# A change to a kernel

A Trainium2 kernel in raw Bass. Each change is traced through the code before it is run; then its result is given, and at the end why.

## The inputs

From the reference program:

~~~python
D_MODEL = 1024
BATCH = 1
SEQ = 1024
DEPTH = 1
DEC_BATCH = 1
DEC_SEQ = 64
PAST_LEN = 256
CHUNK = 64
N_META = 16
EPS = 1e-6
MLA_HEADS = 8
Q_LORA_RANK = 256
KV_LORA_RANK = 128
QK_NOPE_DIM = 64
ROPE_DIM = 32
V_HEAD_DIM = 64
ROPE_THETA = 10000.0
MLA_WIDTH = MLA_HEADS * V_HEAD_DIM
SM_SCALE = (QK_NOPE_DIM + ROPE_DIM) ** -0.5
Q_BLOCK = 128
HG_HEADS = 4
HG_KEY_DIM = 128
HG_VAL_DIM = 128
HG_KEY_WIDTH = HG_HEADS * HG_KEY_DIM
HG_WIDTH = HG_HEADS * HG_VAL_DIM
HG_BLOCK = 16
MIX_WIDTH = MLA_WIDTH + HG_WIDTH
IN_SPLITS = (Q_LORA_RANK, KV_LORA_RANK, ROPE_DIM, HG_KEY_WIDTH, HG_KEY_WIDTH, HG_WIDTH, HG_WIDTH)
IN_WIDTH = sum(IN_SPLITS)
N_GROUPS = 4
EXPERTS_PER_GROUP = 4
N_EXPERTS = N_GROUPS * EXPERTS_PER_GROUP
TOP_K = 2
EXPERT_FF = 256
kernel_name = 'hymba_mla_hgrn2_hmoe_stream'
~~~

The reference program's inputs, by name, type and shape:

~~~text
x_prompt: float32 [1, 1024, 1024]
x_sample: float32 [1, 64, 1024]
cache_ckv: float32 [1, 1, 256, 128]
cache_krope: float32 [1, 1, 256, 32]
state_hgrn: float32 [1, 1, 4, 128, 128]
meta_tokens: float32 [16, 1024]
attn_norm: float32 [1, 1024]
w_in: float32 [1, 1024, 2464]
q_norm: float32 [1, 256]
kv_norm: float32 [1, 128]
w_uq: float32 [1, 256, 8, 96]
w_uk: float32 [1, 128, 8, 64]
w_uv: float32 [1, 128, 8, 64]
hg_lb_logits: float32 [2, 512]
hg_gnorm: float32 [1, 128]
w_o: float32 [1, 1024, 1024]
ffn_norm: float32 [1, 1024]
w_router_group: float32 [1, 1024, 4]
b_router_group: float32 [1, 4]
w_router_expert: float32 [1, 1024, 16]
b_router_expert: float32 [1, 16]
w1: float32 [1, 16, 1024, 256]
w3: float32 [1, 16, 1024, 256]
w2: float32 [1, 16, 256, 1024]
final_norm: float32 [1024]
~~~

## The kernel

This version passes the check below. Parts that the changes do not touch are left out, as marked.

~~~python
from contextlib import ExitStack
import concourse.bass as bass
from concourse import mybir
F32 = mybir.dt.float32
F32R = mybir.dt.float32r
I32 = mybir.dt.int32
BF16 = mybir.dt.bfloat16
ALU = mybir.AluOpType
ACT = mybir.ActivationFunctionType
AX = mybir.AxisListType
P = 128
D = 1024
KC = D // P
NT = 9
LAST = 8
SAMPLE, META = 64, 16
ROWS = [P] * 8 + [SAMPLE + META]
T = 8 * P + SAMPLE + META
# ... lines 19 to 29 left out
NG, EG, NE, FF = 4, 4, 16, 256
PAST = 256
KB = NT + PAST // P
MOE_ROWS = [P] * 8 + [SAMPLE]
SLOT_TILES = (2 * sum(MOE_ROWS) - NE) // P + NE
SLOTS = SLOT_TILES * P
# ... lines 36 to 38 left out
Z_STAGE = 6
# ... lines 40 to 49 left out
C_VALID = C_IOTA + SLOT_TILES
C_TOK = C_VALID + NT
C_HALF = C_TOK + NT
C_END = C_HALF + NT * 4
# ... lines 54 to 84 left out
def hybrid_layer(nc, x_prompt, x_sample, cache_ckv, cache_krope, state_hgrn, meta_tokens, attn_norm, w_in, q_norm,
# ... lines 86 to 90 left out
    parts_floats = KC * T + 2 * KC * 512
    with nc.sbuf_tensor("arena", [P, arena_floats], F32) as arena:
        pass
    below_floats = arena_floats - 2 * parts_floats
    below = ctx.enter_context(nc.sbuf_tensor("below", [P, below_floats], F32))
    high = ctx.enter_context(nc.sbuf_tensor("high", [P, parts_floats], F32R))
    low = ctx.enter_context(nc.sbuf_tensor("low", [P, parts_floats], F32R))
    ps = ctx.enter_context(nc.psum_tensor("ps", [P, 8, 512], F32))
    class Region:
        def __init__(self, base, of=arena, floats=arena_floats):
            self.at, self.of, self.floats = base, of, floats
        def take(self, *dims):
            n = 1
            for d in dims:
                n *= d
            a = self.of[:, self.at:self.at + n]
            self.at += n
            assert self.at <= self.floats, self.at
            if len(dims) == 2:
                a = a.rearrange("p (a b) -> p a b", a=dims[0])
            if len(dims) == 3:
                a = a.rearrange("p (a b c) -> p a b c", a=dims[0], b=dims[1])
            return a
    def sem(name):
        return ctx.enter_context(nc.semaphore(name))
    keep = Region(0)
    tab = keep.take(C_END)
# ... lines 118 to 143 left out
    hi, lo = Region(0, high, parts_floats), Region(0, low, parts_floats)
    x_hi, x_lo = hi.take(KC, T), lo.take(KC, T)
    lead_at = hi.at + KC * 512
    w_hi, w_lo = ([q.take(KC, 512) for _ in range(2)] for q in (hi, lo))
    r = Region(below_floats + lead_at)
    xs = r.take(2, D)
    x_junk = r.take(D)
    assert r.at <= below_floats + parts_floats
    r = Region(below_floats + parts_floats + lead_at)
    x_row = r.take(X_RING, D)
    assert r.at <= arena_floats
    r = Region(hg_base)
# ... lines 156 to 163 left out
    assert r.at <= z_base
    r = Region(z_base)
# ... lines 166 to 168 left out
    hn_row = r.take(D)
    assert r.at <= keep.at
    r = Region(keep.at)
# ... lines 172 to 179 left out
    k_t = r.take(MH, T + PAST)
# ... lines 181 to 184 left out
    wo = r.take(KC, D)
# ... lines 186 to 188 left out
    fn_b = r.take(D)
# ... lines 190 to 192 left out
    p_base = r.at
    p_rows = r.take(3, D)
    p_t = r.take(2, 4, P)
    p_end = r.at
# ... lines 197 to 200 left out
    h_base = r.at
    h_row = r.take(2, D)
    h_stat = r.take(2, 2)
    r = Region(p_base)
    ckv_t = r.take(T + PAST)
    wuk = r.take(MH * NOPE)
    wuv = r.take(MH * VD)
    cache = r.take(2, CR + RD)
    m8 = r.take(P)
    assert r.at <= p_end
    r = Region(hg_base)
# ... lines 212 to 228 stand in the diff
    seg = spread.take(NE * NT)
    xg = r.take(2, D)
    act_h = r.take(FF)
    g_row = r.take(FF)
    y_row = r.take(2, D)
    assert spread.at <= r.at <= below_floats
    hi, lo = Region(0, high, parts_floats), Region(0, low, parts_floats)
# ... lines 236 to 257 stand in the diff
        eng.drain().then_inc(phase_end, 1)
        eng.wait_ge(phase_end, 4 * (n + 1))
    s_tab = sem("s_tab")
    s_tab0 = sem("s_tab0")
# ... lines 262 to 285 left out
    for g, (kind, _, _) in enumerate(GROUPS):
# ... lines 287 to 290 left out
    Z_FIRST = [next(n for n, z in enumerate(Z_OUT) if z[1] == g) for g in range(len(GROUPS))] + [len(Z_OUT)]
    ZN = T // 3
    Z_RING = 6
    Z_SLOT = {}
    for n, z in enumerate(Z_OUT):
# ... lines 296 to 381 left out
    held = None
    for st in STEPS:
        if st[0] == "score" and st[2] >= 2:
            held = st
            continue
        STEPS_ACT.append(st)
        if st[0] == "attn" and held:
            STEPS_ACT.append(held)
            held = None
# ... lines 391 to 443 left out
    s_h1st = sem("s_h1st")
# ... lines 445 to 469 left out
    def evacuate(eng, who, st):
        kind, i, hd = st
        t = ORDER[i] if i < NT else 0
        R = ROWS[t]
        cp = (lambda o, a: eng.activation(o, a, ACT.Copy)) if who == "act" else eng.tensor_copy
        keys = [k for k in (st + (g,) for g in range(2)) if k in PT_GROUP]
        for key in keys:
# ... lines 477 to 483 left out
            if kind == "kb":
# ... lines 485 to 488 left out
                cp(k_t[64:96, :, c:c + n], src[64:96, 3, 0:n].unsqueeze(1).to_broadcast([32, MH, n])).then_inc(rel, 1)
# ... lines 490 to 495 left out
            elif kind in ("wot", "hnt"):
                if kind == "wot":
                    eng.wait_ge(s_kv_out, 16 * 6)
                dst = mix_t if kind == "wot" else hn_t
                cp(dst[:, 4 * half:4 * half + 4, 0:R], src[:, :, 0:R]).then_inc(rel, 1)
            else:
# ... lines 502 to 506 left out
                else:
# ... lines 508 to 510 left out
                    if len(full) < len(bl):
                        ins = cp(p_t[0:SAMPLE, ip % 2, len(full), 0:R], src[0:SAMPLE, len(full), 0:R])
                    ins.then_inc(rel, 1)
    def attention_loads(sp):
# ... lines 515 to 532 left out
        for slot in range(Z_STAGE):
            sp.wait_ge(s_stage[slot], 16 * len(range(slot, len(Z_SLOT), Z_STAGE)))
# ... lines 535 to 543 left out
        sp.dma_start(br_b[:, 0:NG], b_router_group[0:1, :].to_broadcast([P, NG])).then_inc(s_br, 16)
        sp.dma_start(br_b[:, NG:], b_router_expert[0:1, :].to_broadcast([P, NE])).then_inc(s_br, 16)
        sp.dma_start(fn_b, ffn_norm[0:1, :].to_broadcast([P, D])).then_inc(s_fn, 16)
        load_fq(1)
        sp.wait_ge(s_kv_out, 16 * 6)
        def load_residual(i):
            t = ORDER[i]
            if t < 8:
                sp.dma_start(h_row[:, i % 2, :], x_prompt[0, t * P:(t + 1) * P, :]).then_inc(s_xres[i % 2], 32)
            else:
                sp.dma_start(h_row[0:SAMPLE, i % 2, :], x_sample[0]).then_inc(s_xres[i % 2], 16)
# ... lines 555 to 560 stand in the diff
        load_fq(2)
        for i in range(NT):
            t, R = ORDER[i], ROWS[ORDER[i]]
            if i + 2 < NT:
# ... lines 565 to 570 left out
            sp.dma_start(h1_dram[t * P:t * P + R, :], h_row[0:R, i % 2, :]).then_inc(s_h1st, 16)
            sp.wait_ge(s_hn, i + 1)
            sp.dma_start(hn_dram[t * P:t * P + R, :], hn_row[0:R, :]).then_inc(s_hnst, 16)
            if i + 2 < NT:
                sp.wait_ge(s_h1st, 16 * (i + 1))
# ... lines 576 to 579 left out
    def attention_pool(pool, rsqrt_mean):
        pool.memset(fc[:, :, SAMPLE + META:P], 1.0).then_inc(s_pad, 1)
        pool.memset(qc[:, :, SAMPLE + META:P], 0.0).then_inc(s_pad, 1)
        for st in STEPS:
            kind, i, _ = st
            if st == ("score", 0, 0):
                pool.wait_ge(s_wr, 32)
                pool.wait_ge(s_fnc, 16)
                pool.tensor_tensor(wr, wr, fn_c.unsqueeze(2).to_broadcast([P, KC, NG + NE]), ALU.mult).then_inc(s_wrn, 1)
# ... lines 589 to 591 left out
            if kind == "sq":
                R = ROWS[ORDER[i]]
                rsqrt_mean(h_stat[0:R, i % 2, 1:2], h_stat[0:R, i % 2, 0:1], D, s_hsq, s_hrs, i + 1)
    def attention_act(act):
        for st in STEPS_ACT:
# ... lines 597 to 601 left out
            if st in S_JOB:
# ... lines 603 to 612 left out
                if kind == "ho":
# ... lines 614 to 619 left out
                    for hh in range(HH):
                        ins = act.activation(o_sq[0:R, hh, :], o_row[0:R, hh, :], ACT.Square,
# ... lines 622 to 834 left out
    def rotate(dve, link, tm, x1, x2, cos, sin, o1, o2, done):
# ... lines 836 to 840 left out
        dve.tensor_tensor(o2, tm[2], tm[3], ALU.add).then_inc(done, 1)
    def latents_dve(dve, link):
# ... lines 843 to 846 left out
        dve.tensor_tensor(cq, cq, qn_b.unsqueeze(1).to_broadcast([P, NT, QR]), ALU.mult).then_inc(s_zn, 1)
        link(dve.tensor_tensor(ck, ck, z_sq[:, 1, :].unsqueeze(2).to_broadcast([P, NT, CR]), ALU.mult))
        dve.tensor_tensor(ck, ck, kvn_b.unsqueeze(1).to_broadcast([P, NT, CR]), ALU.mult).then_inc(s_zn, 1)
# ... lines 850 to 854 left out
    def attention_dve(dve, link):
# ... lines 856 to 864 left out
        for st in STEPS:
# ... lines 866 to 915 left out
            if st in S_JOB:
# ... lines 917 to 940 left out
                if kind == "vm":
                    dve.wait_ge(s_sps2, k + 1)
                    dve.tensor_tensor(v_meta, ps[:, bank, :], tab[:, C_BD:C_BD + HW], ALU.mult).then_inc(rel, 1)
                if kind == "kn" and i == 0 and hd == 2:
                    pt_wait_done(dve, ("kb", LAST, 0, 0))
                    dve.tensor_copy(m8.rearrange("p (h m) -> p h m", h=MH),
                                    ckv_t[:, MCOL:MCOL + META].unsqueeze(1).to_broadcast([P, MH, META])
                                    ).then_inc(s_m8, 1)
                if kind == "q":
                    s_wait_read(dve, st)
                    sm3 = [a[0:R, t, :].unsqueeze(1).to_broadcast([R, MH, 16]) for a in (c3, s3)]
                    q1, q2 = q_row[0:R, :, NOPE:NOPE + 16], q_row[0:R, :, NOPE + 16:QD]
                    rope(q1, q2, sm3[0], sm3[1], q1, q2, MH, R, s_qrope)
                if kind == "score":
                    a = i * MH + hd
                    w = main_width(t)
                    if hd == 0:
# ... lines 958 to 963 left out
                        if t == LAST:
                            link(dve.memset(meta_row[0:SAMPLE], NEG))
                        dve.tensor_reduce(sm_stat[0:R, 1, :], meta_row[0:R], AX.X, ALU.max)
                    dve.wait_ge(s_sps2, k + 1)
                    S = ps[:, bank:bank + 2, :].rearrange("p a b -> p (a b)")
                    if t == LAST:
                        link(dve.memset(S[SAMPLE:R, 0:w], NEG))
                    else:
                        link(dve.memset(S[0:64, w - 64:w], NEG))
                    link(dve.tensor_reduce(sm_stat[0:R, 0, hd:hd + 1], S[0:R, 0:w], AX.X, ALU.max))
                    dve.tensor_scalar(nbias[0:R, i % 2, hd:hd + 1], sm_stat[0:R, 0, hd:hd + 1],
                                      sm_stat[0:R, 1, hd:hd + 1], -SCALE, ALU.max, ALU.mult).then_inc(s_nb, 1)
                if kind == "wo":
                    dve.wait_ge(s_sps2, k + 1)
                    dve.wait_ge(s_xres[i % 2], 32 * (i // 2 + 1))
                    w = D // WO_PARTS
                    part = h_row[0:R, i % 2, hd * w:(hd + 1) * w]
                    dve.tensor_tensor(part, part, ps[0:R, bank, 0:w], ALU.add).then_inc(rel, 1)
                if kind == "rt":
# ... lines 983 to 985 left out
                    dve.scalar_tensor_tensor(out=logits[0:R, t, :], in0=ps[0:R, bank, 0:NG + NE],
                                             scalar=h_stat[0:R, i % 2, 1:2], in1=br_b[0:R, :], op0=ALU.mult,
                                             op1=ALU.add).then_inc(rel, 1)
            if kind == "mpv":
                mrow = meta_row[0:R]
                dve.wait_ge(s_nb, (i + 1) * MH)
                dve.scalar_tensor_tensor(out=pm_row[0:R], in0=mrow, scalar=SCALE,
                                         in1=nbias[0:R, i % 2, :].unsqueeze(2).to_broadcast([R, MH, META]),
                                         op0=ALU.mult, op1=ALU.add).then_inc(s_dm, 1)
                dve.wait_ge(s_pm, i + 1)
                s_wait_read(dve, ("score", i, MH - 1))
                link(dve.tensor_reduce(sm_stat[0:R, 3, :], pm_row[0:R], AX.X, ALU.add))
                link(dve.tensor_tensor(sm_stat[0:R, 3, :], sm_stat[0:R, 3, :], sm_stat[0:R, 2, :], ALU.add))
# ... lines 999 to 1001 left out
                dve.tensor_tensor(mix_row[0:R, :].rearrange("p (h v) -> p h v", h=MH),
                                  ps[0:R, 6, :].rearrange("p (h v) -> p h v", h=MH),
                                  sm_stat[0:R, 4, :].unsqueeze(2).to_broadcast([R, MH, VD]), ALU.mult
# ... lines 1005 to 1008 left out
                dve.scalar_tensor_tensor(out=hn_row[0:R], in0=h_row[0:R, i % 2, :], scalar=h_stat[0:R, i % 2, 1:2],
                                         in1=fn_b[0:R, :], op0=ALU.mult, op1=ALU.mult).then_inc(s_hn, 1)
    s_rexp_in = sem("s_rexp_in")
# ... lines 1012 to 1018 stand in the diff
    s_onehot = sem("s_onehot")
    s_toki = sem("s_toki")
    s_w13in = [sem(f"s_w13in{i}") for i in range(4)]
# ... lines 1022 to 1027 left out
    s_yst = [sem(f"s_yst{i}") for i in range(2)]
# ... lines 1029 to 1033 left out
    s_mg = sem("s_mg")
    s_mgt = sem("s_mgt")
    s_mga = sem("s_mga")
    s_mgv = sem("s_mgv")
    s_my = sem("s_my")
# ... lines 1039 to 1051 stand in the diff
        return len(range(j, SLOT_TILES, UN))
    def expert_turns(eng, body):
        turns = SLOT_TILES // UN - 1
        assert SLOT_TILES % UN == 0
# ... lines 1056 to 1063 left out
    def is_zero(s):
        return isinstance(s, int) and s == 0
    def chunk(w, c):
        return w[:, 2 * c:2 * c + 2, :]
    def expert(eng, s):
        e = eng.value_load(expert_of[0:1, bass.ds(s, 1)], min_val=0, max_val=NE - 1)
        if is_zero(s):
            return e, None
        return e, e != eng.value_load(expert_of[0:1, bass.ds(s - 1, 1)], min_val=0, max_val=NE - 1)
    def moe_loads(sp):
        sp.wait_ge(s_etab, 1)
        def body(it, j, first, last):
            s = it * UN + j
            e, new = expert(sp, s)
            rows13 = [w[0, bass.ds(e, 1)].rearrange("e (c p) f -> p (e c) f", p=P) for w in (w1, w3)]
            for c in range(WC):
                if not is_zero(s):
                    split = sp.to_reg(WC * (s - 1) + c + 1)
                    if c == 0:
                        sp.wait_ge(s_etab, 1)
                    sp.wait_ge(s_w13lo, split)
# ... lines 1085 to 1122 stand in the diff
        def gather(s):
            if s >= UN:
                pool.wait_ge(s_mx, s - UN + 1)
# ... lines 1126 to 1131 stand in the diff
                if s:
                    pool.wait_ge(s_w2lo, 2 * s + c - 1)
                pool.dma_start(w2_in[:, c], w2[0, bass.ds(e, 1), c * P:(c + 1) * P].rearrange("e p n -> p (e n)"),
                               cond=new).then_inc(s_w2in[c], 16)
# ... lines 1136 to 1138 left out
        for s in range(SLOT_TILES):
            for c in range(2):
                pool.wait_ge(s_w2hi, 2 * s + c + 1)
                pool.tensor_tensor(w2_lo[s % UN][:, c], w2_in[:, c], w2_hi[s % UN][:, c].bitcast(F32),
                                   ALU.subtract).then_inc(s_w2lo, 1)
            if s + 1 < SLOT_TILES:
# ... lines 1145 to 1168 stand in the diff
        def split_weights(s, j):
            for c in range(WC):
                act.wait_ge(s_w13in[c], 32 * (s + 1))
                if c == 0 and not (isinstance(s, int) and s < UN):
# ... lines 1173 to 1181 left out
        def y_half(s, j):
            act.wait_ge(s_my, s + 1)
            return act.activation(y_row[:, j, 0:512], ps[:, 6, :], ACT.Copy).then_inc(s_mya, 1)
        def split_second(s, j):
            if not (isinstance(s, int) and s < UN):
# ... lines 1187 to 1193 left out
        def body(it, j, first, last):
# ... lines 1195 to 1199 left out
            if not start:
                act.wait_ge(s_mg, s)
            act.activation(act_h, ps[:, 3 + j, 0:FF], ACT.Silu).then_inc(s_ms, 1)
# ... lines 1203 to 1214 left out
                split_second(s + 1, (j + 1) % UN)
        expert_turns(act, body)
        free_last(act)
        y_half(SLOT_TILES - 1, (SLOT_TILES - 1) % UN)
# ... lines 1219 to 1228 stand in the diff
        if j == 0:
            if isinstance(it, int) and it < 2:
                return
            n = it - 1
        else:
            n = it
        eng.wait_ge(s_yst[pj], n * 16)
    def free_last(eng):
        s = SLOT_TILES - 1
        eng.wait_ge(s_yst[s % UN], s // UN * 16)
    def moe_pe(pe):
        pe.wait_ge(s_cnt, 1)
        pe.matmul(ps[:, 0, 0:NT * NE], tab[:, C_TRI:C_TRI + P], rt[:, 15, :], start=True, stop=True)
        pe.matmul(ps[:, 1, 0:NT * NE], ones, rt[:, 15, :], start=True, stop=True).then_inc(s_rank, 1)
        pe.matmul(ps[:, 3, 0:P], ones, tab[:, C_TRI:C_TRI + P], start=True, stop=True).then_inc(s_col, 1)
        for k in range(2):
            for t in range(NT):
                n = k * NT + t
                if t == 0:
                    pe.wait_ge(s_onehot, 3 + k)
# ... lines 1249 to 1254 stand in the diff
            pe.matmul(out, x_hi, w_lo, start=False, stop=False)
            return pe.matmul(out, x_lo, w_hi, start=False, stop=stop)
        def turn(s, it, j):
            pe.wait_ge(s_xg[j], 16 * (it + 1))
# ... lines 1259 to 1264 left out
        def down(s, j):
# ... lines 1266 to 1269 left out
            if not is_zero(s):
                pe.wait_ge(s_mya, s)
                pe.wait_ge(s_myv, s)
# ... lines 1273 to 1280 left out
        def body(it, j, first, last):
            s = it * UN + j
            start = first and j == 0
            if not first:
                pe.wait_ge(s_mg, s - UN + 1)
# ... lines 1286 to 1299 left out
            pe.wait_ge(s_mg, s + 1)
# ... lines 1301 to 1303 left out
            for c in range(2):
                ins = pe.transpose(ps[:, 2, c * P:(c + 1) * P], g_row[:, c * P:(c + 1) * P], ident)
            ins.then_inc(s_mgt, 1)
        expert_turns(pe, body)
        down(SLOT_TILES - 1, (SLOT_TILES - 1) % UN)
        end_phase(pe, 2)
    def moe_dve(dve, link):
        row = lambda k: rt[:, k, :]
        v9 = lambda k, n: rt[:, k, 0:NT * n].rearrange("p (t n) -> p t n", t=NT)
        col = lambda k: rt[:, k, 0:NT]
        w4 = tab[:, C_W4:C_W4 + 4].unsqueeze(1).to_broadcast([P, NT, 4])
        def bc(x, n):
            return x.unsqueeze(2).to_broadcast([P, NT, n])
        def first_max(x, m, oh, tmp, tmp1):
            link(dve.tensor_reduce(m, x, AX.X, ALU.max))
            link(dve.tensor_tensor(tmp, x, bc(m, 4), ALU.is_equal))
            link(dve.tensor_tensor(tmp, tmp, w4, ALU.mult))
            link(dve.tensor_reduce(tmp1, tmp, AX.X, ALU.max))
# ... lines 1322 to 1327 left out
        t16 = rt[:, 10, :].rearrange("p (t g j) -> p t g j", t=NT, g=NG)
        link(dve.tensor_tensor(t16, le.rearrange("p t (g j) -> p t g j", g=NG),
                               oh_g.unsqueeze(3).to_broadcast([P, NT, NG, EG]), ALU.mult))
        link(dve.tensor_reduce(sel, t16.rearrange("p t g j -> p t j g"), AX.X, ALU.add))
        first_max(sel, m_1, oh_1, tmp, t1)
        link(dve.scalar_tensor_tensor(out=sel, in0=oh_1, scalar=-3e38, in1=sel, op0=ALU.mult, op1=ALU.add))
        first_max(sel, m_2, oh_2, tmp, t1)
        oh_b = v9(9, 4)
        link(dve.tensor_tensor(oh_g, oh_g, bc(tab[:, C_VALID:C_VALID + NT], 4), ALU.mult))
        link(dve.tensor_tensor(oh_b, oh_1, oh_2, ALU.add))
        def expert_row(k, oh, order="p (t g j) -> p t g j"):
            return dve.tensor_tensor(rt[:, k, :].rearrange(order, t=NT, g=NG),
                                     oh_g.unsqueeze(3).to_broadcast([P, NT, NG, EG]),
                                     oh.unsqueeze(2).to_broadcast([P, NT, NG, EG]), ALU.mult)
        expert_row(15, oh_b, "p (g j t) -> p t g j").then_inc(s_cnt, 1)
        link(dve.tensor_tensor(rt[:, 8, 0:36].rearrange("p (t n) -> p t n", t=NT), lg, bc(m_g, 4), ALU.subtract))
        dve.tensor_tensor(rt[:, 8, 36:45], m_2, m_1, ALU.subtract).then_inc(s_rexp_in, 1)
        expert_row(13, oh_1)
        link(expert_row(14, oh_2))
        dve.wait_ge(s_rexp, 1)
        link(dve.tensor_reduce(t1, rt[:, 8, 0:36].rearrange("p (t n) -> p t n", t=NT), AX.X, ALU.add))
        link(dve.reciprocal(t1, t1))
        link(dve.tensor_scalar(col(11), rt[:, 8, 36:45], 1.0, None, ALU.add))
# ... lines 1351 to 1356 stand in the diff
        incl_t = rt[:, 16, :].rearrange("p (e t) -> p e t", e=NE)
        link(dve.tensor_tensor_scan(rt[:, 16, :], seg,
                                    ps[:, 1, 0:NT * NE], 0.0, ALU.mult, ALU.add))
        count = incl_t[:, :, NT - 1]
        tiles, incl, offs, zero = (rt[:, 17, k * NE:(k + 1) * NE] for k in range(1, 5))
        dve.memset(zero, 0.0)
        over = rt[:, 18, :].rearrange("p (e k) -> p e k", e=NE)
        link(dve.tensor_tensor(over, count.unsqueeze(2).to_broadcast([P, NE, 9]),
                               tab[:, C_THR:C_THR + 9].unsqueeze(1).to_broadcast([P, NE, 9]), ALU.is_gt))
        link(dve.tensor_reduce(tiles, over, AX.X, ALU.add))
        link(dve.tensor_tensor_scan(incl, tiles, zero, 0.0, ALU.add, ALU.add))
        dve.tensor_tensor(places, incl_t.rearrange("p e t -> p t e"),
                          ps[:, 0, 0:NT * NE].rearrange("p (e t) -> p t e", t=NT), ALU.add)
        le_tab = rt[:, 19:23, :].rearrange("p a b -> p (a b)")[:, 0:SLOT_TILES * NE].rearrange(
            "p (s e) -> p s e", s=SLOT_TILES)
        link(dve.tensor_tensor(le_tab, incl.unsqueeze(1).to_broadcast([P, SLOT_TILES, NE]),
                               tab[:, C_IOTA:C_IOTA + SLOT_TILES].unsqueeze(2).to_broadcast([P, SLOT_TILES, NE]),
                               ALU.is_le))
        dve.tensor_tensor(offs, incl, tiles, ALU.subtract)
        link(dve.tensor_reduce(rt[:, 23, 0:SLOT_TILES], le_tab, AX.X, ALU.add))
        link(dve.tensor_scalar(offs, offs, float(P), None, ALU.mult))
        dve.tensor_scalar(expert_of, rt[:, 23, 0:SLOT_TILES], float(NE - 1), None, ALU.min).then_inc(s_etab, 1)
        link(dve.tensor_tensor(places, places, offs.unsqueeze(1).to_broadcast([P, NT, NE]), ALU.add))
        both = rt[:, 13:15, :].rearrange("p k (t e) -> p k t e", t=NT)
# ... lines 1381 to 1387 stand in the diff
        link(dve.tensor_scalar(low_end, slot, 1.0 / P, None, ALU.mult))
        link(dve.tensor_tensor(at_least, wide(low_end), iota, ALU.is_ge))
        link(dve.tensor_reduce(tile, at_least, AX.X, ALU.add))
        link(dve.scalar_tensor_tensor(out=place, in0=tile, scalar=-float(P), in1=slot, op0=ALU.mult, op1=ALU.add))
        link(dve.scalar_tensor_tensor(out=is_tile, in0=iota, scalar=1.0, in1=wide(tile), op0=ALU.add, op1=ALU.is_equal))
        dve.wait_ge(s_col, 1)
        dve.tensor_scalar(tok_at[:, :, SLOT_TILES:2 * SLOT_TILES], is_tile, tab[:, C_TOK:C_TOK + 1], None,
                          ALU.mult).then_inc(s_onehot, 1)
        for k in range(2):
            some = slice(k * NT, (k + 1) * NT)
            if k == 0:
                dve.tensor_tensor(tok_at[:, :, 0:SLOT_TILES].rearrange("p (k t) s -> p k t s", k=2),
                                  is_tile.rearrange("p (k t) s -> p k t s", k=2),
                                  tab[:, C_THR:C_THR + NT].unsqueeze(1).unsqueeze(3)
                                  .to_broadcast([P, 2, NT, SLOT_TILES]), ALU.mult).then_inc(s_onehot, 1)
            dve.tensor_tensor(pos_at[:, some, :], place[:, some].unsqueeze(2).to_broadcast([P, NT, P]),
                              ps[:, 3, 0:P].unsqueeze(1).to_broadcast([P, NT, P]), ALU.is_equal).then_inc(s_onehot, 1)
        dve.wait_ge(s_tokt, 1)
        link(dve.tensor_reduce(rt[:, 23, 0:SLOT_TILES], ps[:, 2, 0:2 * SLOT_TILES].rearrange("p (k s) -> p s k", k=2),
                               AX.X, ALU.add))
        dve.tensor_copy(tok_i, rt[:, 23, 0:SLOT_TILES]).then_inc(s_toki, 1)
        def split_weights(s, j):
            for c in range(WC):
                dve.wait_ge(s_w13in[c], 32 * (s + 1))
                dve.wait_ge(s_w13hi, WC * s + c + 1)
                if c == 0 and not (isinstance(s, int) and s < UN):
                    dve.wait_ge(s_mh, s - UN + 1)
                dve.tensor_tensor(chunk(w13_lo[j], c), chunk(w13_in, c), chunk(w13_hi[j], c).bitcast(F32),
                                  ALU.subtract).then_inc(s_w13lo, 1)
        def turned(s):
            for half in range(2):
# ... lines 1419 to 1421 left out
                hs = slice(4 * half, 4 * half + 4)
                dve.tensor_tensor(xg_lo[:, hs, :], ps[:, half, :].rearrange("p (a b) -> p a b", a=4),
                                  xg_hi[:, hs, :].bitcast(F32), ALU.subtract).then_inc(s_mxv, 1)
        def y_half(s, j):
# ... lines 1426 to 1433 stand in the diff
            if not last:
                split_weights(s + 1, (j + 1) % UN)
# ... lines 1436 to 1442 stand in the diff
                if not first:
                    free_y(dve, it, j)
                y_half(s - 1, (j - 1) % UN)
            dve.wait_ge(s_mga, s + 1)
            if not start:
                dve.wait_ge(s_my, s)
            dve.tensor_tensor(g_lo, ps[:, 2, 0:2 * P].rearrange("p (a b) -> p a b", a=2),
                              g_hi.bitcast(F32),
                              ALU.subtract).then_inc(s_mgv, 1)
        expert_turns(dve, body)
        free_last(dve)
# ... lines 1454 to 1478 stand in the diff
        return w_in[0].rearrange("(c p) n -> p c n", p=P)[:, 2 * c:2 * c + 2, a:a + n]
    def lo_done(g):
        return 2 + 4 * g
# ... lines 1482 to 1491 left out
    def split_lo(eng, g, c, done):
        n = GROUPS[g][2]
        eng.wait_ge(s_whi, 4 * g + c + 1)
        eng.tensor_tensor(w_lo[g % 2][:, 2 * c:2 * c + 2, 0:n], w_raw[:, g % 2, 2 * c:2 * c + 2, 0:n],
                          w_hi[g % 2][:, 2 * c:2 * c + 2, 0:n].bitcast(F32), ALU.subtract).then_inc(done, 1)
    blk = ctx.enter_context(nc.Block())
    @blk.sync
    def _(sp):
        sp.dma_start(tab[:, C_ID:C_ID + P], table[:, C_ID:C_ID + P]).then_inc(s_tab0, 16)
        sp.dma_start(tab[:, C_HALF:C_END], table[:, C_HALF:C_END]).then_inc(s_tab0, 16)
        def load_x(t):
            if t >= X_RING:
                sp.wait_ge(s_xs, t - X_RING + 1)
            if t < 8:
                sp.dma_start(x_row[:, t % X_RING, :], x_prompt[0, t * P:(t + 1) * P, :]).then_inc(s_xrow[t % X_RING], 32)
            else:
                sp.dma_start(x_row[0:SAMPLE, t % X_RING, :], x_sample[0]).then_inc(s_xrow[t % X_RING], 16)
                sp.dma_start(x_row[SAMPLE:SAMPLE + META, t % X_RING, :], meta_tokens).then_inc(s_xrow[t % X_RING], 16)
# ... lines 1510 to 1519 left out
        sp.dma_start(an_b, attn_norm[0:1, :].to_broadcast([P, D])).then_inc(s_norm_w, 16)
# ... lines 1521 to 1525 left out
        sp.dma_start(tab[:, C_ID + P:C_HALF], table[:, C_ID + P:C_HALF]).then_inc(s_tab, 16)
        sp.dma_start(masks, level_masks).then_inc(s_tab, 16)
        sp.dma_start(qn_b, q_norm[0:1, :].to_broadcast([P, QR])).then_inc(s_nw, 16)
        sp.dma_start(kvn_b, kv_norm[0:1, :].to_broadcast([P, CR])).then_inc(s_nw, 16)
        sp.dma_start(gn_b, hg_gnorm[0:1, :].to_broadcast([P, HK])).then_inc(s_hin, 16)
# ... lines 1531 to 1533 left out
        for n, (kind, g, m, k) in enumerate(Z_OUT):
            if n == Z_FIRST[g] and 2 <= g + 1 < len(GROUPS):
                load_w(g + 1)
            if n == Z_FIRST[3]:
                sp.wait_ge(s_zn, 3)
                lat, rop = z_mla[:, :, QR:QR + CR], z_mla[:, :, QR + CR:ZA]
                for dst_p, dst_s, src in ((ckv_prompt, ckv_sample, lat), (krope_prompt, krope_sample, rop)):
                    sp.dma_start(dst_p[0, 0, META:, :].rearrange("(t p) c -> p t c", p=P),
                                 src[:, 0:8, :]).then_inc(s_kv_out, 16)
                    sp.dma_start(dst_p[0, 0, 0:META, :], src[SAMPLE:SAMPLE + META, LAST, :]).then_inc(s_kv_out, 16)
                    sp.dma_start(dst_s[0, 0], src[0:SAMPLE, LAST, :]).then_inc(s_kv_out, 16)
            if kind == "mla":
                continue
            slot = Z_SLOT[n] % Z_STAGE
            rows = slice(col0(m), col0(m) + ROWS[m])
            if kind == "v":
                sp.wait_ge(s_zev, n + 1)
                sp.dma_start(v_dram[rows, :], stage[0:ROWS[m], slot, :]).then_inc(s_stage[slot], 16)
            if kind == "gate":
                sp.wait_ge(s_gs, m + 1)
                sp.dma_start(g_dram[rows, :], stage[0:ROWS[m], slot, :]).then_inc(s_stage[slot], 16)
            if kind == "q":
                sp.wait_ge(s_zev, n + 1)
                sp.dma_start(q_dram[:, m, k * ZN:(k + 1) * ZN], stage[:, slot, 0:ZN]).then_inc(s_stage[slot], 16)
            if kind == "f":
                sp.wait_ge(s_fk, n - Z_FIRST[g] + 1)
                sp.dma_start(f_dram[:, m, k * ZN:(k + 1) * ZN], stage[:, slot, 0:ZN]).then_inc(s_stage[slot], 16)
# ... lines 1561 to 1565 left out
    def _(pool):
        def rsqrt_mean(out, ssq, n, before, after, count, eps=EPS):
            pool.wait_ge(before, count)
            pool.tensor_scalar(out, ssq, 1.0 / n, eps, ALU.mult, ALU.add).then_inc(s_pool, 1)
# ... lines 1570 to 1595 left out
    def _(act):
# ... lines 1597 to 1610 left out
        def z_evacuate(n):
# ... lines 1612 to 1617 left out
            slot, turn = Z_SLOT[n] % Z_STAGE, Z_SLOT[n] // Z_STAGE
            if turn:
                act.wait_ge(s_stage[slot], 16 * turn)
            func = {"v": ACT.Copy, "gate": ACT.Silu, "q": ACT.Silu, "f": ACT.Sigmoid}[kind]
            if kind in ("f", "q"):
                act.activation(stage[:, slot, 0:ZN], ps[:, bank, 0:ZN], func).then_inc(s_zev, 1)
            else:
                act.activation(stage[0:ROWS[m], slot, :], ps[0:ROWS[m], bank, :], func).then_inc(s_zev, 1)
# ... lines 1626 to 1712 left out
    def _(dve):
        def link(ins):
            dve_chain[0] += 1
            ins.then_inc(s_dve, 1)
            dve.wait_ge(s_dve, dve_chain[0])
# ... lines 1718 to 1727 left out
        def x_low(t):
            for half in range(2):
                cols = slice(col0(t), col0(t) + ROWS[t])
                dve.wait_ge(s_xhi, 2 * t + half + 1)
                dve.tensor_tensor(x_lo[:, 4 * half:4 * half + 4, cols],
                                  ps[:, 6 + half, :].rearrange("p (a b) -> p a b", a=4)[:, :, 0:ROWS[t]],
                                  x_hi[:, 4 * half:4 * half + 4, cols].bitcast(F32), ALU.subtract).then_inc(s_xlo, 1)
# ... lines 1735 to 1751 left out
        dve.tensor_tensor(lb[:, 0, :], lbl[:, 0, :], lb[:, 2, :], ALU.subtract).then_inc(s_lb, 1)
        dve.tensor_tensor(lb[:, 1, :], lbl[:, 1, :], lb[:, 2, :], ALU.subtract).then_inc(s_lb, 1)
# ... lines 1754 to 1758 left out
        for n in range(Z_FIRST[4], Z_FIRST[5]):
# ... lines 1760 to 1762 left out
            dve.tensor_scalar(w, w, lb[:, 1, m:m + 1], lb[:, 0, m:m + 1], ALU.mult, ALU.add).then_inc(s_fk, 1)
# ... lines 1764 to 1788 left out
~~~

## The check

Each version is built for the chip and then run in the instruction-level simulator with its race detector on. The run must end, and the outputs must be finite and agree with the reference within bounds. A version can fail by a data race, a semaphore race, a deadlock, NaN or inf, wrong values, a read of memory that it has not written, or a refusal by the build. The simulator fills memory that was never written with NaN and refuses most reads of bytes that still belong to an earlier tile. The race detector takes semaphore waits and drains, with what follows from them, as order. Queue order serves between TensorE's matmuls and transposes, except in the row-tile case below; on another engine it does not order a compute instruction's write after an earlier compute instruction's read, whatever the distance. It also counts as data races, when nothing orders them, two engines on one PSUM bank and 32-partition quadrant, reads included; two matmuls from different row tiles of one tiling mode into one bank and quadrant; and two Pool instructions in which different Q7 cores both read or both write the same 16 partitions, the cores being counted from each operand's start partition. A wait on an engine's compute instruction covers its earlier compute instructions. Most reads of SBUF or PSUM bytes last written under another tensor's name are refused, padding included.

## Change 1, to the kernel above

~~~diff
--- before.py
+++ after.py
@@ -212,17 +212,17 @@
     rt = r.take(24, NT * NE)
     expert_of = r.take(SLOT_TILES).bitcast(I32)
     gates = r.take(2, NT)
-    slot_i = r.take(2, NT).bitcast(I32)
+    row_i = r.take(SLOT_TILES).bitcast(I32)
+    slot_gate = r.take(SLOT_TILES)
+    gate_now = r.take(2)
     tok_i = r.take(SLOT_TILES).bitcast(I32)
     r = Region(r.at, below, below_floats)
     w13_in = r.take(KC, 2 * FF)
     w2_in = r.take(2, D)
     r = Region(r.at)
     spread = Region(r.at)
-    is_tile = spread.take(2 * NT, SLOT_TILES)
     spread.at = (spread.at + 1) // 2 * 2
     tok_at = spread.take(2 * NT, SLOT_TILES).bitcast(BF16)
-    pos_at = spread.take(2 * NT, P // 2).bitcast(BF16)
     at_least = spread.take(2 * NT, SLOT_TILES)
     slot_f = spread.take(4, 2 * NT)
     places = spread.take(NT, NE)
@@ -236,22 +236,25 @@
     (w13_hi, w13_lo), (w2_hi, w2_lo) = ([[q.take(*dims) for _ in range(2)] for q in (hi, lo)]
                                         for dims in ((KC, 2 * FF), (2, D)))
     (xg_hi, xg_lo), (g_hi, g_lo) = ([q.take(*dims) for q in (hi, lo)] for dims in ((KC, P), (2, P)))
+    late = Region(below_floats + hi.at)
+    is_tile = late.take(2 * NT, SLOT_TILES)
+    pos_at = late.take(2 * NT, P // 2).bitcast(BF16)
+    more_at = late.take(2 * NT, 2 * SLOT_TILES).bitcast(BF16)
+    gate_rest = late.take(2, 2 * NT)
+    gate_part = late.take(3, NT).bitcast(BF16)
+    row_f = late.take(3, SLOT_TILES)
+    assert late.at <= below_floats + parts_floats
     r = Region(keep.at + 8000)
-    FB = 4
-    res = r.take(FB, D)
-    ya = r.take(FB, D)
-    yb = r.take(FB, D)
-    y_out = r.take(FB, D)
+    res = r.take(NT, D)
     fin_b = r.take(D)
     y_sq = r.take(D)
     y_stat = r.take(2, NT)
-    h1_dram = nc.dram_tensor("h1_dram", [T, D], F32).ap()
+    h1_dram = nc.dram_tensor("h1_dram", [T + P, D], F32).ap()
     hn_dram = nc.dram_tensor("hn_dram", [T, D], F32).ap()
     v_dram = nc.dram_tensor("v_dram", [T, HW], F32).ap()
     g_dram = nc.dram_tensor("g_dram", [T, HW], F32).ap()
     q_dram = nc.dram_tensor("q_dram", [P, HH, T], F32).ap()
     f_dram = nc.dram_tensor("f_dram", [P, HH, T], F32).ap()
-    y_dram = nc.dram_tensor("y_dram", [SLOTS, D], F32).ap()
     phase_end = sem("phase_end")
     phases = {"n": 0}
     def end_phase(eng, n):
@@ -555,6 +558,7 @@
                 sp.dma_start(h_row[SAMPLE:SAMPLE + META, i % 2, :], meta_tokens).then_inc(s_xres[i % 2], 16)
         load_residual(0)
         load_residual(1)
+        sp.dma_start(h1_dram[T:T + P, :], x_prompt[0, 0:P, :]).then_inc(s_spare, 16)
         s_wait_read(sp, ("ho", 0, 0))
         sp.dma_start(hgrn_sample[0, 0].rearrange("h k v -> k h v"), state_s).then_inc(s_out, 16)
         load_vg(1)
@@ -1012,7 +1016,11 @@
     s_rexp = sem("s_rexp")
     s_cnt = sem("s_cnt")
     s_rank = sem("s_rank")
-    s_slots = sem("s_slots")
+    s_spare = sem("s_spare")
+    s_gate = sem("s_gate")
+    s_more = sem("s_more")
+    s_moreps = sem("s_moreps")
+    s_rowi = sem("s_rowi")
     s_etab = sem("s_etab")
     s_tokt = sem("s_tokt")
     s_col = sem("s_col")
@@ -1039,13 +1047,11 @@
     s_mya = sem("s_mya")
     s_myv = sem("s_myv")
     s_fin_w = sem("s_fin_w")
-    s_res = [sem(f"s_res{i}") for i in range(FB)]
-    s_yab = [sem(f"s_yab{i}") for i in range(FB)]
-    s_comb = sem("s_comb")
+    s_res = [sem(f"s_res{i}") for i in range(NT)]
     s_ysq = sem("s_ysq")
     s_yrs = sem("s_yrs")
     s_yo = sem("s_yo")
-    s_yout = [sem(f"s_yout{i}") for i in range(FB)]
+    s_yout = sem("s_yout")
     UN = 2
     WC = 4
     def uses(j):
@@ -1085,38 +1091,21 @@
                 for k in range(2):
                     sp.dma_start(w13_in[:, 2 * c:2 * c + 2, k * FF:(k + 1) * FF], rows13[k][:, 2 * c:2 * c + 2, :],
                                  cond=new).then_inc(s_w13in[c], 16)
-            if not isinstance(s, int) or s >= 3:
-                store_y(s - 3)
-                sp.dma_start(y_dram[bass.ds((s - 3) * P, P), :], y_row[:, (j + 1) % UN, :]).then_inc(
-                    s_yst[(j + 1) % UN], 16)
-        def store_y(s):
-            sp.wait_ge(s_mya, s + 1)
-            sp.wait_ge(s_myv, s + 1)
         expert_turns(sp, body)
-        for s in range(SLOT_TILES - 3, SLOT_TILES):
-            store_y(s)
-            sp.dma_start(y_dram[s * P:(s + 1) * P, :], y_row[:, s % UN, :]).then_inc(s_yst[s % UN], 16)
         sp.wait_ge(phase_end, 12)
         sp.dma_start(fin_b, final_norm.rearrange("(a n) -> a n", a=1).to_broadcast([P, D])).then_inc(s_fin_w, 16)
-        def load_res(t):
-            R = MOE_ROWS[t]
-            if t >= FB:
-                sp.wait_ge(s_yo, t - FB + 1)
-            sp.dma_start(res[0:R, t % FB, :], h1_dram[t * P:t * P + R, :]).then_inc(s_res[t % FB], 16)
-        sp.wait_ge(s_h1st, 16 * NT)
-        for t in range(FB):
-            load_res(t)
+        for j in range(UN):
+            sp.wait_ge(s_yst[j], 16 * uses(j))
         for t in range(NT):
             R = MOE_ROWS[t]
+            sp.dma_start(res[0:R, t, :], h1_dram[t * P:t * P + R, :]).then_inc(s_res[t], 16)
+        for t in range(NT):
             sp.wait_ge(s_yo, t + 1)
             if t < 8:
-                sp.dma_start(y_prompt[0, t * P:(t + 1) * P, :], y_out[:, t % FB, :]).then_inc(s_yout[t % FB], 16)
+                sp.dma_start(y_prompt[0, t * P:(t + 1) * P, :], res[:, t, :]).then_inc(s_yout, 16)
             else:
-                sp.dma_start(y_sample[0], y_out[0:SAMPLE, t % FB, :]).then_inc(s_yout[t % FB], 16)
-            if t + FB < NT:
-                load_res(t + FB)
-        for j in range(FB):
-            sp.wait_ge(s_yout[j], 16 * len(range(j, NT, FB)))
+                sp.dma_start(y_sample[0], res[0:SAMPLE, t, :]).then_inc(s_yout, 16)
+        sp.wait_ge(s_yout, 16 * NT)
     def moe_pool(pool, rsqrt_mean):
         pool.wait_ge(s_toki, 1)
         pool.wait_ge(s_hnst, 16 * NT)
@@ -1126,6 +1115,18 @@
             pool.indirect_dma_start(
                 out=xg[:, s % UN, :], out_offset=None, in_=hn_dram,
                 in_offset=bass.IndirectOffsetOnAxis(ap=tok_i[:, s:s + 1], axis=0)).then_inc(s_xg[s % UN], 16)
+        def scatter(s):
+            if s == 0:
+                pool.wait_ge(s_rowi, 1)
+                pool.wait_ge(s_h1st, 16 * NT)
+                pool.wait_ge(s_spare, 16)
+            else:
+                pool.wait_ge(s_yst[(s - 1) % UN], 16 * ((s - 1) // UN + 1))
+            pool.wait_ge(s_mya, s + 1)
+            pool.wait_ge(s_myv, s + 1)
+            pool.indirect_dma_start(
+                out=h1_dram, out_offset=bass.IndirectOffsetOnAxis(ap=row_i[:, s:s + 1], axis=0),
+                in_=y_row[:, s % UN, :], in_offset=None, compute_op=ALU.add).then_inc(s_yst[s % UN], 16)
         def load_second(s):
             e, new = expert(pool, s)
             for c in range(2):
@@ -1145,24 +1146,14 @@
                 load_second(s + 1)
             if s + UN < SLOT_TILES:
                 gather(s + UN)
+            if s >= 2:
+                scatter(s - 2)
+        for s in range(SLOT_TILES - 2, SLOT_TILES):
+            scatter(s)
         end_phase(pool, 2)
-        for j in range(UN):
-            pool.wait_ge(s_yst[j], 16 * uses(j))
-        def fetch(t):
-            if t >= FB:
-                pool.wait_ge(s_comb, t - FB + 1)
-            for k, dst in enumerate((ya, yb)):
-                pool.indirect_dma_start(
-                    out=dst[0:MOE_ROWS[t], t % FB, :], out_offset=None, in_=y_dram,
-                    in_offset=bass.IndirectOffsetOnAxis(ap=slot_i[0:MOE_ROWS[t], k, t:t + 1], axis=0)
-                    ).then_inc(s_yab[t % FB], 16)
-        for t in range(FB):
-            fetch(t)
         for t in range(NT):
             R = MOE_ROWS[t]
             rsqrt_mean(y_stat[0:R, 1, t:t + 1], y_stat[0:R, 0, t:t + 1], D, s_ysq, s_yrs, t + 1)
-            if t + FB < NT:
-                fetch(t + FB)
     def moe_act(act):
         act.wait_ge(s_rexp_in, 1)
         act.activation(rt[:, 8, 0:45], rt[:, 8, 0:45], ACT.Exp).then_inc(s_rexp, 1)
@@ -1219,10 +1210,10 @@
         end_phase(act, 2)
         for t in range(NT):
             R = MOE_ROWS[t]
-            act.wait_ge(s_comb, t + 1)
+            act.wait_ge(s_res[t], 16)
             if t:
                 act.wait_ge(s_ysq, t)
-            act.activation(y_sq[0:R], res[0:R, t % FB, :], ACT.Square,
+            act.activation(y_sq[0:R], res[0:R, t, :], ACT.Square,
                            accum_out=y_stat[0:R, 0, t:t + 1]).then_inc(s_ysq, 1)
     def free_y(eng, it, j):
         pj = (j - 1) % UN
@@ -1249,6 +1240,13 @@
                 ins = pe.matmul(ps[:, 2, 0:2 * SLOT_TILES], pos_at[0:MOE_ROWS[t], n, :], tok_at[0:MOE_ROWS[t], n, :],
                                 start=n == 0, stop=n == 2 * NT - 1)
         ins.then_inc(s_tokt, 1)
+        pe.wait_ge(s_more, 4)
+        for k in range(2):
+            for t in range(NT):
+                n = k * NT + t
+                ins = pe.matmul(ps[:, 5, 0:4 * SLOT_TILES], pos_at[0:MOE_ROWS[t], n, :], more_at[0:MOE_ROWS[t], n, :],
+                                start=n == 0, stop=n == 2 * NT - 1)
+        ins.then_inc(s_moreps, 1)
         def product(out, parts, w, start, stop):
             (x_hi, x_lo), (w_hi, w_lo) = parts, w
             pe.matmul(out, x_hi, w_hi, start=start, stop=False)
@@ -1351,6 +1349,12 @@
         link(dve.reciprocal(col(11), col(11)))
         link(dve.tensor_tensor(gates[:, 0, :], t1, col(11), ALU.mult))
         link(dve.tensor_tensor(gates[:, 1, :], gates[:, 0, :], rt[:, 8, 36:45], ALU.mult))
+        left = gates.rearrange("p k t -> p (k t)")
+        for n in range(3):
+            link(dve.tensor_copy(gate_part[:, n, :], left))
+            if n < 2:
+                link(dve.tensor_tensor(gate_rest[:, n, :], left, gate_part[:, n, :], ALU.subtract))
+                left = gate_rest[:, n, :]
         dve.memset(seg.rearrange("p (e t) -> p e t", e=NE)[:, :, 1:], 1.0)
         link(dve.memset(seg.rearrange("p (e t) -> p e t", e=NE)[:, :, 0:1], 0.0))
         dve.wait_ge(s_rank, 1)
@@ -1381,7 +1385,6 @@
         link(dve.tensor_tensor(both, both, places.unsqueeze(1).to_broadcast([P, 2, NT, NE]), ALU.mult))
         slot, tile, place, low_end = (slot_f[:, k, :] for k in range(4))
         link(dve.tensor_reduce(slot.rearrange("p (k t) -> p k t", k=2), both, AX.X, ALU.add))
-        dve.tensor_copy(slot_i, slot.rearrange("p (k t) -> p k t", k=2)).then_inc(s_slots, 1)
         def wide(x):
             return x.unsqueeze(2).to_broadcast([P, 2 * NT, SLOT_TILES])
         iota = tab[:, C_IOTA:C_IOTA + SLOT_TILES].unsqueeze(1).to_broadcast([P, 2 * NT, SLOT_TILES])
@@ -1426,8 +1429,24 @@
             dve.wait_ge(s_my, s + 1)
             dve.tensor_copy(y_row[:, j, 512:1024], ps[:, 7, :]).then_inc(s_myv, 1)
         split_weights(0, 0)
+        dve.tensor_copy(more_at[:, :, 0:SLOT_TILES], is_tile).then_inc(s_more, 1)
+        for n in range(3):
+            dve.tensor_tensor(more_at[:, :, (n + 1) * SLOT_TILES:(n + 2) * SLOT_TILES], is_tile,
+                              gate_part[:, n, :].unsqueeze(2).to_broadcast([P, 2 * NT, SLOT_TILES]),
+                              ALU.mult).then_inc(s_more, 1)
         dve.wait_ge(s_mx, 1)
         turned(0)
+        dve.wait_ge(s_moreps, 1)
+        held, far = ps[:, 5, 0:SLOT_TILES], row_f[:, 2, :]
+        dve.tensor_reduce(slot_gate, ps[:, 5, SLOT_TILES:4 * SLOT_TILES].rearrange("p (k s) -> p s k", k=3), AX.X, ALU.add)
+        link(dve.tensor_scalar(row_f[:, 0, :], held, -1.0, 1.0, ALU.mult, ALU.add))
+        link(dve.tensor_scalar(far, row_f[:, 0, :], tab[:, C_TOK:C_TOK + 1], float(T), ALU.mult, ALU.add))
+        link(dve.tensor_tensor(row_f[:, 1, :], far, row_f[:, 0, :], ALU.mult))
+        link(dve.tensor_tensor(row_f[:, 1, :], row_f[:, 1, :], rt[:, 23, 0:SLOT_TILES], ALU.add))
+        dve.tensor_copy(row_i, row_f[:, 1, :]).then_inc(s_rowi, 1)
+        def link_gate(s, j):
+            dve.tensor_copy(gate_now[:, j:j + 1], slot_gate[:, bass.ds(s, 1)]).then_inc(s_gate, 1)
+            dve.wait_ge(s_gate, s + 1)
         def body(it, j, first, last):
             s = it * UN + j
             start = first and j == 0
@@ -1436,7 +1455,9 @@
             dve.wait_ge(s_ms, s + 1)
             if not start:
                 dve.wait_ge(s_mgt, s)
-            dve.tensor_tensor(g_row, act_h, ps[:, 3 + j, FF:2 * FF], ALU.mult).then_inc(s_mg, 1)
+            link_gate(s, j)
+            dve.scalar_tensor_tensor(out=g_row, in0=act_h, scalar=gate_now[:, j:j + 1], in1=ps[:, 3 + j, FF:2 * FF],
+                                     op0=ALU.mult, op1=ALU.mult).then_inc(s_mg, 1)
             if not last:
                 turned(s + 1)
             if not start:
@@ -1454,25 +1475,12 @@
         y_half(SLOT_TILES - 1, (SLOT_TILES - 1) % UN)
         end_phase(dve, 2)
         dve.wait_ge(s_fin_w, 16)
-        def finish(t):
+        for t in range(NT):
             R = MOE_ROWS[t]
             dve.wait_ge(s_yrs, t + 1)
-            if t >= FB:
-                dve.wait_ge(s_yout[t % FB], 16 * (t // FB))
-            dve.scalar_tensor_tensor(out=y_out[0:R, t % FB, :], in0=res[0:R, t % FB, :], scalar=y_stat[0:R, 1, t:t + 1],
-                                     in1=fin_b[0:R, :], op0=ALU.mult, op1=ALU.mult).then_inc(s_yo, 1)
-        for t in range(NT):
-            R = MOE_ROWS[t]
-            dve.wait_ge(s_res[t % FB], 16 * (t // FB + 1))
-            dve.wait_ge(s_yab[t % FB], 32 * (t // FB + 1))
-            x = res[0:R, t % FB, :]
-            link(dve.scalar_tensor_tensor(out=x, in0=ya[0:R, t % FB, :], scalar=gates[0:R, 0, t:t + 1], in1=x,
-                                          op0=ALU.mult, op1=ALU.add))
-            dve.scalar_tensor_tensor(out=x, in0=yb[0:R, t % FB, :], scalar=gates[0:R, 1, t:t + 1], in1=x,
-                                     op0=ALU.mult, op1=ALU.add).then_inc(s_comb, 1)
-            if t:
-                finish(t - 1)
-        finish(NT - 1)
+            x = res[0:R, t, :]
+            dve.scalar_tensor_tensor(out=x, in0=x, scalar=y_stat[0:R, 1, t:t + 1], in1=fin_b[0:R, :], op0=ALU.mult,
+                                     op1=ALU.mult).then_inc(s_yo, 1)
     N_OUT = 2
     def w_rows(g, c):
         _, a, n = GROUPS[g]
~~~

### Trace

1. The hunks in order.
 - Arena, low part: `slot_i` gives way to `row_i` (32), `slot_gate` (32) and `gate_now` (2); `is_tile` and `pos_at` leave `spread`.
 - Arena, high part: a `late` region behind `g_hi` holds `is_tile`, `pos_at`, `more_at`, `gate_rest`, `gate_part` and `row_f`. `res` gets NT slots; `ya`, `yb`, `y_out` and `y_dram` go; `h1_dram` gains 128 rows.
 - `attention_loads`: one DRAM copy fills rows T to T+127, on `s_spare`.
 - Semaphores: `s_spare`, `s_gate`, `s_more`, `s_moreps`, `s_rowi` arrive; `s_slots`, `s_yab`, `s_comb` go.
 - `moe_loads`: the y stores go, and `res` loads wait on `s_yst`.
 - `moe_pool`: an accumulating `scatter` replaces `fetch`.
 - `moe_act`: Square waits on `s_res[t]`.
 - `moe_pe`: 18 matmuls into bank 5.
 - `moe_dve`: gate splitting, `more_at`, `slot_gate`, `row_i`, `link_gate`, a gated `g_row`, a shorter finish.

2. Sizes. SLOT_TILES = (2·1088−16)//128 + 16 = 32. High use up to `late`: 8192 + 4096 + 1024 + 256 = 13568. `late` takes 576 + 1152 + 1152 + 36 + 27 + 96 = 3039, ending at 16607, under parts_floats = 8832 + 8192 = 17024. `gate_part` is 3×9 floats, so 3×18 bf16, matching `left`. `more_at` is 18×64 floats, so 128 bf16, which is four blocks of 32. `spread` only shrinks.

3. Can a gather overwrite the moved arrays? `spread` shares bytes with `xg`, and gathers start at `s_toki`. `is_tile` and `pos_at` are now read after that, by `more_at` and the new matmuls, but they lie in `late`, beyond `g_hi`. `tok_at` stays in `spread` and is last read before `s_tokt`, ahead of `s_toki`. No overlap remains.

4. Names in `late`: all arrays are views of `arena`, and DVE writes each before any read: `gate_part` and `gate_rest` in the split loop, `is_tile`, `pos_at`, `more_at`, `row_f` later. Earlier users of those bytes on the compute engines are behind `end_phase`. Could an attention-phase store still be reading there? Only DMA sources such as `h_row` matter; its address and lines 576 to 579 are left out, so nothing printed shows an overlap.

5. Gate split: `link(dve.tensor_copy(gate_part[:, n, :], left))`, then the linked difference, so each read follows its write. Three bf16 pieces carry about 24 bits. The products with 0/1 `is_tile` are exact in bf16, and each output column has one nonzero term.

6. PE and DVE order at the start. DVE: `tok_i`, `split_weights(0, 0)`, four `more_at` writes (`s_more` = 4), wait `s_mx` 1, `turned(0)`, wait `s_moreps`. PE: `s_tokt`, wait `s_more` 4, 18 matmuls, then turn 0. DVE reaches 4 without needing turn 0; its split needs sp loads behind `s_etab` and the ACT split. No cycle. Bank 5: the printed MoE banks are 0, 1 (turned), 2, 3 and 4 (3+j), 6 and 7 (y), so DVE reads bank 5 after `s_moreps` with no other writer. `start=n == 0` opens one group, with a 128-column output.

7. Row indices. `held` is 1 for a filled slot, else 0. Empty: `row_f[0]` = 1, `far` = p + 1104, row = p + 1104 + 0. Filled: `row_f[0]` = 0, so row = token. Empty rows run 1104 to 1231, within T + P = 1232. Are indices unique in one DMA? The Trainium skill's DMA page says that a repeated destination loses addends. One slot tile belongs to one expert, a token's two experts differ, and empties differ by partition. Unique.

8. Across scatters, two tiles may hit the same token. `pool.wait_ge(s_yst[(s - 1) % UN], 16 * ((s - 1) // UN + 1))`: s=1 waits slot 0 for 16; s=2 waits slot 1 for 16; s=31 waits slot 0 for 16·16. Each scatter starts after the previous one landed, so no read-modify-write overlaps, and no two in flight share a semaphore. The first also waits on `s_h1st` 16·9 and `s_spare` 16, so all rows are initialised. The DMA is issued from Pool, as accumulation requires.

9. y_row reuse. `free_y` for j=1 waits `it*16` on slot 0: y of 2·it follows `it` scatters. For j=0 it waits `(it-1)*16` on slot 1. `free_last` waits slot 1 for 240, fifteen scatters, up to tile 29. These counts fit the new increments.

10. Deadlock in the Pool stream? Iteration s needs `s_w2hi` 2s+2, gather(s+2) waits `s_mx` ≥ s+1, then scatter(s−2) waits `s_mya`, `s_myv` ≥ s−1. Trip 2: scatter(0) needs y(0), made in body 1. Middle trip 10: scatter(8) needs y(8), made in body 9, which needs y(6) stored: scatter(6), issued in Pool trip 8. Trip 8 waits for work up to turn 8, `s_w2hi` 18 and y(6), from body 7. Last: scatters 30 and 31 follow the loop; ACT and DVE produce y(31) before their end, with only scatter 29 required. Progress holds; ACT's exact left-out order is not seen.

11. `link_gate`. The copy of `slot_gate[:, bass.ds(s, 1)]` uses the same index form as `expert_of`. It increments `s_gate`, and the wait for s+1 precedes the scalar read. Does the write of `gate_now[:, j]` overtake the read two tiles before? `dve.wait_ge(s_mgt, s)` stands in front: the transposes of s−1 waited on `s_mg`, so `g_row` of s−1 and everything earlier on DVE is done. `slot_gate`'s unlinked reduce is covered by the later `link` waits. The fused instruction has only one PSUM tensor, bank 3+j; the pointer scalar is in SBUF.

12. `row_i` for Pool: `s_rowi` on the final copy, waited in scatter(0). `rt[:, 23]` holds the tokens since the linked reduce. `row_f` steps are linked one by one.

13. Removed waits at the end. sp drops its own `s_h1st` wait, but waits `s_yst[j]` for 16·uses(j) = 256 each before loading `res`; scatters come after Pool's `s_h1st`. `fin_b` loads before that wait, at keep.at + 17216. Can it hit `y_row` still being scattered? `y_row` ends at about hg_base + 14356, and hg_base lies below keep.at. Disjoint, and `y_sq` and `y_stat` lie higher still.

14. Finish. ACT waits `s_res[t]` 16, squares; Pool waits `s_ysq`; DVE waits `s_yrs` t+1, so its in-place write follows the Square read; sp stores after `s_yo`. Each t has its own slot, so no reuse; `s_yout` is awaited only at the full 16·9. Empty slots multiply finite rows by gate 0 and add to spare rows.

15. Weighing: no printed line yields a fault. The riskiest new access is the accumulating scatter to `h1_dram`, closed by the `s_yst` wait on the preceding scatter and by the unique spare rows. What remains uncertain is the hidden placement of attention DMA sources against `late`. The forecast is a pass.

Verdict before the run: it passes the check (chance of passing: 77 in 100).

### Result

The version passed the check. It also gave the right result on a Trainium2 chip.

## Why change 1 passed

A near version failed with a data race:

~~~text
RaceCondition: Single-core race (core 0)
READ(arena) without proper synchronization with prior op WRITE(arena) that updates s_xg0 to 16, but this READ only waited on s_xg0 >= 0. The prior op is SDMA packets on SWDGE queue 0 (qPoolDynamic) engines 0,1,2,3,4,5,6,7,8,9,10,11,12,13,14,15 (#0 on engine 0).
Prior Instruction I-1183 :  PL DMACopy out=[dt.float32@arena_set+11851:[[53200, 128], [1, 1024]]] in=[dt.float32@hn_dram_set:[[1024, 1104], [1, 1024]], dt.int32@arena_set+5675:[[53200, 128], [1, 1]], R[Pool_last_index_1181]] queue=qPoolDynamic mode=Copy oob_is_err=True cce_op=AluOpType.bypass single_packet=False ant_dge_precooked=False  update:S[s_xg0]+=16
[cut]
~~~

From that version to this one:

~~~diff
--- before.py
+++ after.py
@@ -222,17 +222,10 @@
     r = Region(r.at)
     spread = Region(r.at)
-    is_tile = spread.take(2 * NT, SLOT_TILES)
     spread.at = (spread.at + 1) // 2 * 2
     tok_at = spread.take(2 * NT, SLOT_TILES).bitcast(BF16)
-    pos_at = spread.take(2 * NT, P // 2).bitcast(BF16)
     at_least = spread.take(2 * NT, SLOT_TILES)
     slot_f = spread.take(4, 2 * NT)
     places = spread.take(NT, NE)
     seg = spread.take(NE * NT)
-    gate_rest = spread.take(2, 2 * NT)
-    gate_part = spread.take(3, NT).bitcast(BF16)
-    spread.at = (spread.at + 1) // 2 * 2
-    more_at = spread.take(2 * NT, 2 * SLOT_TILES).bitcast(BF16)
-    row_f = spread.take(3, SLOT_TILES)
     xg = r.take(2, D)
     act_h = r.take(FF)
@@ -244,4 +237,12 @@
                                         for dims in ((KC, 2 * FF), (2, D)))
     (xg_hi, xg_lo), (g_hi, g_lo) = ([q.take(*dims) for q in (hi, lo)] for dims in ((KC, P), (2, P)))
+    late = Region(below_floats + hi.at)
+    is_tile = late.take(2 * NT, SLOT_TILES)
+    pos_at = late.take(2 * NT, P // 2).bitcast(BF16)
+    more_at = late.take(2 * NT, 2 * SLOT_TILES).bitcast(BF16)
+    gate_rest = late.take(2, 2 * NT)
+    gate_part = late.take(3, NT).bitcast(BF16)
+    row_f = late.take(3, SLOT_TILES)
+    assert late.at <= below_floats + parts_floats
     r = Region(keep.at + 8000)
     res = r.take(NT, D)
~~~

The easiest place to break was the storage of `is_tile` and `pos_at`. `spread` and `xg` start at the same `r.at`, and `pool.wait_ge(s_toki, 1)` lets the first gather write `xg`. Change 1 reads `is_tile` after that, in the `more_at` instructions, and `pos_at` again in the new bank 5 matmuls.

`late = Region(below_floats + hi.at)` keeps both apart from `xg`, together with `more_at`, `gate_rest`, `gate_part` and `row_f`.

The near version left them in `spread`. Its message shows the gather writing 1024 floats per partition from arena offset 11851 and a READ that waited only on `s_xg0 >= 0`. There `is_tile` filled 11851 to 12426, inside `xg` slot 0 (11851 to 12874), while `pos_at` started at 13004, in slot 1. Of the arrays read after `s_toki`, only `is_tile` lies in slot 0, so the reader was likely a DVE `more_at` instruction; the message cuts its name.

The rule, from the check's text and the message, is that a compute instruction's read overlapping a DMA write needs a wait or an explicit drain that orders them. `tok_at` may stay in `spread`, because the `s_tokt` matmuls that read it finish before `s_toki`.

The trace in hindsight. The forecast was right, and step 3 decided it: it asked whether a gather could overwrite the moved arrays and closed that with `late`, the point where the near version raced. Step 2's sizes recount to 3039 floats ending at 16607 of 17024.

Step 5 is false in "each output column has one nonzero term": a column holds 128 slot positions, and it is each element that has at most one nonzero term, none where the slot is empty.

The pass settles for this run the doubt in step 4 about attention DMA sources against `late`, and the one in step 10 about ACT's order; both rested on left-out lines. Step 7 also took the contents of `C_TOK` from left-out lines.

To carry over. When a change adds later readers of scratch that shares bytes with a DMA destination, check that each array still read after the semaphore releasing that DMA lies outside the destination.
